# A change to a kernel

A Trainium2 kernel in raw Bass. Each change is traced through the code before it is run; then its result is given, and at the end why.

## The inputs

From the reference program:

~~~python
D_MODEL = 1024
BATCH = 1
SEQ = 512
DEPTH = 1
DEC_BATCH = 8
DEC_SEQ = 4
PAST_LEN = 4096
PAGE_SIZE = 128
D_CONV = D_MODEL
CONV_WIDTH = 31
CONV_BUF = CONV_WIDTH - 1
M_HEADS = 4
D_M = 2 * D_MODEL
DV = D_M // M_HEADS
DK = DV // 2
D_QK = M_HEADS * DK
D_FF = 4 * D_MODEL
CHUNK = 128
EPS = 1e-6
FGATE_BIAS_INIT = 3.0
IN_SIZES = (D_CONV, D_CONV, D_QK, D_QK, D_M, D_M, M_HEADS, M_HEADS, D_MODEL, D_MODEL)
D_IN = sum(IN_SIZES)
kernel_name = "conformer_mlstm_gated_hybrid_step"
_drawn_inputs = setup_inputs
def setup_inputs(seed: int = 0) -> dict:
    key = jax.random.key(seed)
    ks = jax.random.split(key, 32)
    nrm = jax.random.normal
    f32 = jnp.float32
    x_prompt = nrm(ks[0], (BATCH, SEQ, D_MODEL), f32)
    x_sample = nrm(ks[1], (DEC_BATCH, DEC_SEQ, D_MODEL), f32)
    state_conv = nrm(ks[2], (DEPTH, DEC_BATCH, CONV_BUF, D_CONV), f32)
    state_C = 0.1 * nrm(ks[3], (DEPTH, DEC_BATCH, M_HEADS, DV, DK), f32)
    state_n = 0.5 * nrm(ks[4], (DEPTH, DEC_BATCH, M_HEADS, DK), f32)
    state_m = nrm(ks[5], (DEPTH, DEC_BATCH, M_HEADS), f32)
    def gain(k, n):
        return 1.0 + 0.05 * nrm(k, (DEPTH, n), f32)
    f_start = sum(IN_SIZES[:7])
    b_in = 0.02 * nrm(ks[8], (DEPTH, D_IN), f32)
    b_in = b_in.at[:, f_start:f_start + M_HEADS].add(FGATE_BIAS_INIT)
    return {
        "x_prompt": x_prompt,
        "x_sample": x_sample,
        "state_conv": state_conv,
        "state_C": state_C,
        "state_n": state_n,
        "state_m": state_m,
        "g_pre_mix": gain(ks[6], D_MODEL),
        "w_in": nrm(ks[7], (DEPTH, D_MODEL, D_IN), f32) * D_MODEL ** -0.5,
        "b_in": b_in,
        "w_dw": nrm(ks[9], (DEPTH, CONV_WIDTH, D_CONV), f32) * CONV_WIDTH ** -0.5,
        "b_dw": 0.02 * nrm(ks[10], (DEPTH, D_CONV), f32),
        "g_cln": gain(ks[11], D_CONV),
        "b_cln": 0.02 * nrm(ks[12], (DEPTH, D_CONV), f32),
        "w_conv_out": nrm(ks[13], (DEPTH, D_CONV, D_MODEL), f32) * D_CONV ** -0.5,
        "g_mh": gain(ks[14], D_M),
        "w_m_out": nrm(ks[15], (DEPTH, D_M, D_MODEL), f32) * D_M ** -0.5,
        "w_o": nrm(ks[16], (DEPTH, D_MODEL, D_MODEL), f32) * D_MODEL ** -0.5,
        "g_post_mix": gain(ks[17], D_MODEL),
        "g_pre_ff": gain(ks[18], D_MODEL),
        "w_ff1": nrm(ks[19], (DEPTH, D_MODEL, D_FF), f32) * D_MODEL ** -0.5,
        "b_ff1": 0.02 * nrm(ks[20], (DEPTH, D_FF), f32),
        "w_ff2": nrm(ks[21], (DEPTH, D_FF, D_MODEL), f32) * D_FF ** -0.5,
        "b_ff2": 0.02 * nrm(ks[22], (DEPTH, D_MODEL), f32),
        "g_post_ff": gain(ks[23], D_MODEL),
    }
def setup_inputs(seed=0):
    import zlib
    import numpy as np
    out = dict(_drawn_inputs(seed))
    spreads = {}
    factors = {'b_cln': 5.042, 'b_ff1': 4.228, 'b_ff2': 6.01}
    for name, (base, spread) in spreads.items():
        noise = np.random.default_rng([zlib.crc32(name.encode()), seed]).standard_normal(out[name].shape)
        drawn = base * np.exp(spread * noise) if base else spread * noise
        out[name] = __import__('jax').numpy.asarray(drawn.astype(out[name].dtype))
    for name, factor in factors.items():
        out[name] = (out[name] * factor).astype(out[name].dtype)
    return out
~~~

## The kernel

This version passes the check below. Parts that the changes do not touch are left out, as marked.

~~~python
import concourse.bass as bass
from concourse import mybir
from contextlib import ExitStack
P = 128
D_MODEL = 1024
KT = D_MODEL // P
SEQ = 512
DEC_B, DEC_T = 8, 4
NS = DEC_B * DEC_T
TT = SEQ + NS
FRONT = 256
BACK = TT - FRONT
PARTS = ((0, FRONT), (FRONT, TT))
WIDTH = 31
# ... lines 15 to 17 left out
HEADS = 4
DV, DK = 512, 256
VT, QT = DV // P, DK // P
ST = SEQ // P
EPS = 1e-6
RING = 4
C_RING = 4
HID = 16
PERHEAD = 2 * QT + 2 * VT
# ... lines 27 to 30 left out
C_MEM = C_CONV + KT
C_OUT = C_MEM + 2 * KT
C_FF = C_OUT + KT
# ... lines 34 to 41 stand in the diff
S_HEAD = KT
S_GATE = S_HEAD + HEADS * USES_HEAD
# ... lines 44 to 53 left out
    COLS[_name] = _at
    _at += _n
# ... lines 56 to 66 stand in the diff
        self.n, self.off = 0, 0
    def loop(self, i, per):
# ... lines 69 to 72 left out
    def add(self):
        self.n += 1
        return self.off + self.n
def hybrid_layer(nc, xT, wstream, w_gates, cols, b_gates, b_v, w_dw, hist, c_in, n_in, m_in,
# ... lines 77 to 83 left out
    with ctx:
        cursor = [4224]
        def at(name, shape, dt, where=None):
            size = 4
            for n in shape[1:]:
                size *= n
            size = (size + 31) // 32 * 32
            where_ = cursor[0] if where is None else where
            t = nc.alloc_sbuf_tensor_at(name, shape, dt, offset=where_)
            if where is None:
                cursor[0] += size
            assert max(cursor[0], where_ + size) <= 229344, (name, cursor[0])
            return t
# ... lines 97 to 100 left out
        wdw = at("wdw", [P, KT, WIDTH], f32)
        ones = at("ones", [P, P], f32)
        ident = at("ident", [P, P], f32)
        causal = at("causal", [P, P], f32)
        causal_s = at("causal_s", [NS, DEC_B, DEC_T], f32)
        own = at("own", [NS, DEC_B], f32)
        nold = at("nold", [P, HEADS, QT, DEC_B], f32)
        nnew = at("nnew", [P, HEADS, QT, DEC_B], f32)
        npn = at("npn", [P, HEADS, QT], f32)
        eps = at("eps", [P, 1], f32)
# ... lines 111 to 117 stand in the diff
        ahi = at("ahi", [P, KT, TT], f32r)
        alo = at("alo", [P, KT, TT], f32r)
        mhi = at("mhi", [P, 2 * KT, TT], f32r, xa0)
        hm0 = cursor[0]
# ... lines 122 to 129 left out
        u0 = cursor[0]
        u = at("u", [P, KT, UCOLS], f32)
        y = at("y", [P, KT, TT], f32, u0)
        tmp0 = cursor[0]
        vtok = at("vtok", [P, ST + 1, DV], f32)
# ... lines 135 to 141 stand in the diff
        kT = at("kT", [P, QT, TT], f32)
        hb = at("hb", [P, N_ROW], f32)
        wkp = at("wkp", [P, ST], f32)
        bv = at("bv", [P, DV], f32, cursor[0])
        hr = at("hr", [P, 2, SEQ], f32)
        sg = at("sg", [P, TT], f32, cursor[0])
        sqh = at("sqh", [P, 2, SEQ], f32)
# ... lines 149 to 166 stand in the diff
        row = {}
        for name in ("ig", "fg", "ex", "B", "a", "M", "one"):
# ... lines 169 to 174 left out
        assert rw + 64 <= hs0 + DV * 4
# ... lines 176 to 188 left out
        psum = [ctx.enter_context(nc.psum_tensor(f"product{s}", [P, 2, 512], f32)) for s in range(2)]
        side = ctx.enter_context(nc.psum_tensor("side", [P, 4, 512], f32))
# ... lines 191 to 194 left out
        def sem(name):
            return ctx.enter_context(nc.semaphore(name))
# ... lines 197 to 200 left out
        c_loaded = [sem(f"c_loaded{s}") for s in range(C_RING)]
        c_saved = [sem(f"c_saved{s}") for s in range(C_RING)]
# ... lines 203 to 205 left out
        ready = [sem(f"ready{s}") for s in range(2)]
        drained = [sem(f"drained{s}") for s in range(2)]
        pool_step, dve_step, ex_ready = sem("pool_step"), sem("dve_step"), sem("ex_ready")
# ... lines 209 to 212 left out
        gw_hi, gw_lo, gates_ready, fx_ready, ln_ready, rex_ready, rex_done, rows_ready, rowT_ready, rowT_used = (
# ... lines 214 to 217 left out
        st_ready, w_diag, w_ready, pt_ready = sem("st_ready"), sem("w_diag"), sem("w_ready"), sem("pt_ready")
        expm_ready, wkp_ready, vs_hi, vs_all, kh_ready, ops_ready = (sem(n) for n in (
            "expm_ready", "wkp_ready", "vs_hi", "vs_all", "kh_ready", "ops_ready"))
        den_ready, den_abs, sden_ready, sden_abs = sem("den_ready"), sem("den_abs"), sem("sden_ready"), sem("sden_abs")
        snum_ready, hs_ready, hs_sq, hs_var, hs_std, hs_norm, hst_ready, hst_used = (sem(n) for n in (
# ... lines 223 to 225 left out
        kl_ready, kst_ready = sem("kl_ready"), sem("kst_ready")
# ... lines 227 to 234 left out
        def c(name, j):
            return col[:, bass.ds(COLS[name] + j, 1)]
        def tile(buf, j, lo=0, n=TT):
            return buf[:, bass.ds(j, 1), lo:lo + n]
        def wait_filled(eng, h, name):
# ... lines 240 to 242 left out
            else:
                eng.wait_ge(ready[s], len(BY_SLOT[s]) * h + (BY_SLOT[s].index(name) + 1))
            return s
# ... lines 246 to 251 stand in the diff
            return across(psum[s][:, :, :], lo, hi).rearrange("p (a t) -> p a t", a=1)
        @block.sync
        def _(sp):
# ... lines 255 to 264 left out
            sp.dma_start(nold[:, :, :, :], n_in).then_inc(const_in, 16)
            def load(first, last):
                with sp.Fori(first, last) as i:
                    for s in range(2):
                        sp.wait_ge(lo_done, 2 * i + (s - 1))
                        sp.dma_start(wraw[:, s, :, :],
                                     stream[bass.ds(i, 1), s, :, :, :].rearrange("a p k m -> p (a k) m")).then_inc(raw_in[s], 16)
# ... lines 272 to 285 left out
        def _(pool):
            pool.memset(eps[:, :], EPS).then_inc(pool_step, 1)
            pool.memset(ones[:, :], 1.0).then_inc(pool_step, 1)
            pool.memset(ident[:, :], 0.0).then_inc(pool_step, 1)
            pool.memset(causal[:, :], 0.0).then_inc(pool_step, 1)
            pool.memset(causal_s[:, :, :], 0.0).then_inc(pool_step, 1)
            pool.memset(own[:, :], 1.0).then_inc(pool_step, 1)
            pool.memset(u[:, :, 0:HIST], 0.0).then_inc(pool_step, 1)
            pool.memset(qm[:, :, :], 0.0).then_inc(pool_step, 1)
            pool.memset(row["one"][:, :], 1.0).then_inc(pool_step, 1)
            pool.wait_ge(pool_step, 9)
            pool.affine_select(out=ident[:, :], in_=ident[:, :], compare_op=ALU.not_equal, fill=1.0, base=0,
                               pattern=[[-1, P]], channel_multiplier=1).then_inc(pool_step, 1)
            pool.affine_select(out=causal[:, :], in_=causal[:, :], compare_op=ALU.is_ge, fill=-1e30, base=0,
                               pattern=[[1, P]], channel_multiplier=-1).then_inc(pool_step, 1)
            pool.affine_select(out=causal_s[:, :, :], in_=causal_s[:, :, :], compare_op=ALU.is_ge, fill=-1e30, base=0,
                               pattern=[[DEC_T, DEC_B], [1, DEC_T]], channel_multiplier=-1).then_inc(pool_step, 1)
            pool.wait_ge(pool_step, 12)
            pool.affine_select(out=causal_s[:, :, :], in_=causal_s[:, :, :], compare_op=ALU.is_ge, fill=-1e30, base=0,
                               pattern=[[-DEC_T, DEC_B], [0, DEC_T]], channel_multiplier=1).then_inc(pool_step, 1)
            pool.affine_select(out=own[:, :], in_=own[:, :], compare_op=ALU.is_ge, fill=0.0, base=0,
                               pattern=[[-DEC_T, DEC_B]], channel_multiplier=1).then_inc(pool_step, 1)
# ... lines 308 to 313 stand in the diff
            pool.wait_ge(rows_ready, 1)
            pool.dma_start(rows_dram, rout[:, :]).then_inc(rows_out, 16)
            pool.dma_start(m_p, rout[:, R_M + SEQ - 1:R_M + SEQ]).then_inc(small_saved, 16)
            pool.dma_start(m_s, rout[:, R_M + SEQ:R_M + TT]).then_inc(small_saved, 16)
            pool.wait_ge(rows_out, 16)
            c_in5 = c_in.rearrange("(h b) p k v -> h b p k v", h=HEADS)
            c_s5 = c_s.rearrange("(h b) p k v -> h b p k v", h=HEADS)
            def rows_load(h):
# ... lines 322 to 341 stand in the diff
                apart(pool)
# ... lines 343 to 350 stand in the diff
            for ct in range(KT):
                pool.dma_start(conv_p[:, ct, :], u[:, ct, SEQ:SEQ + HIST]).then_inc(conv_saved, 16)
                src = u[:, ct, HIST + SEQ:].rearrange("p (b r) -> p b r", r=SROW)[:, :, DEC_T:SROW]
                pool.dma_start(conv_s[:, ct, :, :], src).then_inc(conv_saved, 16)
# ... lines 355 to 363 stand in the diff
                bias_load(h + 1)
            states(HEADS - 1)
# ... lines 366 to 371 left out
            for n in range(2):
                for j in range(1, KT, 2):
                    pool.wait_ge(y_scaled, KT * n + j + 1)
                    if n == 0:
                        pool.tensor_tensor(yc[:, j, :], y[:, j, :], sgm[:, j, :], ALU.add).then_inc(x1_ready[1], 1)
                    else:
                        pool.tensor_tensor(y[:, j, :], y[:, j, :], yc[:, j, :], ALU.add).then_inc(out_ready[1], 1)
        @block.scalar
        def _(act):
# ... lines 381 to 424 left out
            def sample_operands():
                act.wait_ge(opnd_lo, KT)
                for q, part in enumerate((ahi, alo)):
                    act.activation(asmp[:, :, q, :], part[:, :, SEQ:TT].bitcast(f32), ACT.Copy).then_inc(asmp_ready, 1)
            def glu(i, after={}):
                for k in range(4):
                    hi(i, 4, k + 3)
                    if k % 2 == 0:
                        j = 2 * i + k // 2
                        act.wait_ge(chunk_done, 4 * i + k + 1)
                        if k > 0:
                            act.wait_ge(drained[1], j)
                        act.activation(sg[:, :].rearrange("p (a t) -> p a t", a=1), slot(0), ACT.Sigmoid,
                                       bias=c("b_ug", j)).then_inc(drained[0], 1)
                    for step in after.get(k, ()):
                        step()
                act.wait_ge(drained[1], 2 * i + 2)
# ... lines 442 to 446 left out
            act.wait_ge(rowT_ready, 1)
            for s in range(ST + 1):
# ... lines 449 to 456 stand in the diff
                def was_drained(name):
                    wait_drained(act, h, name)
                def split(k):
                    hi(h, PERHEAD, C_HEAD + k)
                split(3)
# ... lines 462 to 468 stand in the diff
                    act.activation(pt[:, PT_AT[s] + P:PT_AT[s] + SEQ - P * s], hb[:, R_NEGM + P * (s + 1):R_NEGM + SEQ],
                                   ACT.Exp, bias=acol[:, s, bass.ds(h, 1)]).then_inc(w_ready, 1)
                split(5)
                s = use("k0")
                act.activation(kT[:, 0:1, :], slot(s), ACT.Identity, bias=c("b_k", 2 * h)).then_inc(drained[s], 1)
                split(6)
                split(7)
                s = use("k1")
                act.activation(kT[:, 1:2, :], slot(s), ACT.Identity, bias=c("b_k", 2 * h + 1)).then_inc(drained[s], 1)
                act.wait_ge(w_diag, 5 * h + 5)
                apart(act)
# ... lines 480 to 486 stand in the diff
                act.wait_ge(kh_ready, h + 1)
                act.wait_ge(kl_ready, h + 1)
# ... lines 489 to 496 stand in the diff
                    for q in (2 * half, 2 * half + 1):
                        act.activation(kw[:, q, :], side[:, half, DK * (q % 2):DK * (q % 2 + 1)], ACT.Copy,
                                       scale=wkp[:, q:q + 1]).then_inc(kt_used, 1)
                split(8)
                was_drained("v4")
                act.activation(vst[0:NS, :], vtok[0:NS, ST, :], ACT.Copy).then_inc(vs_hi, 1)
                act.activation(vst[64:96, :], vtok[0:NS, ST, :], ACT.Copy).then_inc(vs_all, 1)
                split(9)
                split(10)
                for k in range(VT):
                    split(11 + k)
                    s = use(f"o{k}")
                    act.activation(tile(hm, 4 * h + k), slot(s), ACT.Sigmoid, bias=c("b_o", 4 * h + k)).then_inc(drained[s], 1)
                    if k == 0:
# ... lines 511 to 535 stand in the diff
                act.activation(sqacc[:, :], sqacc[:, :], ACT.Exp, scale=-0.5).then_inc(std_ready, 1)
            act.wait_ge(head_done, HEADS)
            act.wait_ge(cst_saved, 16 * HEADS)
            for s in range(C_RING):
                act.wait_ge(c_saved[s], 16 * (DEC_B // C_RING) * HEADS)
            with act.Fori(0, KT // 4) as i:
                for k in range(4):
# ... lines 543 to 545 left out
                    act.activation(tile(sgm, j), slot(k % 2), ACT.Sigmoid, bias=c("b_gm", j)).then_inc(drained[k % 2], 1)
# ... lines 547 to 622 left out
        def _(dve):
            V = nc.vector
            st = Steps()
            def mark(ins):
                ins.then_inc(dve_step, 1)
                return st.add()
# ... lines 629 to 694 left out
            def gate_max():
# ... lines 696 to 700 left out
                for t in range(1, DEC_T):
                    dve.wait_ge(dve_step, n)
                    n = mark(V.tensor_tensor(seq("M")[:, :, t], seq("M")[:, :, t - 1], seq("a")[:, :, t], ALU.max))
                dve.wait_ge(dve_step, n)
            def gate_rows():
                dve.wait_ge(dve_step, st.n)
# ... lines 707 to 712 left out
                V.tensor_tensor(rout[:, R_WK:R_DEC].rearrange("h (b t) -> h b t", t=DEC_T), seq("a"),
                                seq("M")[:, :, DEC_T - 1:DEC_T].broadcast_to([HEADS, DEC_B, DEC_T]), ALU.subtract).then_inc(rex_ready, 1)
                V.tensor_tensor(rout[:, R_DEC:N_ROW], m0[:, :], last, ALU.subtract).then_inc(rex_ready, 1)
            def gate_done():
                dve.wait_ge(rex_done, 1)
                dve.wait_ge(dve_step, st.n)
                V.tensor_copy(row["one"][:, 0:4], row["one"][:, 4:8]).then_inc(rows_ready, 1)
            glu(0)
            glu(1, {0: (gate_logits,), 1: (gate_decay,), 2: (gate_max,), 3: (gate_rows,)})
# ... lines 722 to 732 stand in the diff
                def use(name):
                    return wait_filled(dve, h, name)
# ... lines 735 to 738 left out
                def taps(first, last):
                    for tap in range(first, last):
                        for q in range(2):
                            w = wdw[:, bass.ds(2 * h + q, 1), tap].rearrange("p a -> p (a)")
                            src = tile(u, 2 * h + q, tap, SEQ)
                            sum_ = accp[:, q:q + 1, :]
                            if tap == 0:
                                ins = V.tensor_scalar(sum_, src, w, c("b_dw", 2 * h + q), ALU.mult, ALU.add)
                            else:
                                dve.wait_ge(dve_step, conv_at[q])
                                ins = V.scalar_tensor_tensor(sum_, src, w, sum_, ALU.mult, ALU.add)
                            conv_at[q] = mark(ins)
# ... lines 751 to 755 left out
                def sample_sum(q, n):
                    dve.wait_ge(dve_step, n)
# ... lines 758 to 760 left out
                s = use("q0")
                V.tensor_scalar(qT[:, 0:1, :], slot(s), c("b_q", 2 * h), DK ** -0.5, ALU.add, ALU.mult).then_inc(drained[s], 1)
                taps(0, 2)
                split(4)
                s = use("q1")
                V.tensor_scalar(qT[:, 1:2, :], slot(s), c("b_q", 2 * h + 1), DK ** -0.5, ALU.add, ALU.mult).then_inc(drained[s], 1)
                dve.wait_ge(hb_in, 16 * h + 16)
# ... lines 768 to 787 stand in the diff
                was_drained("k1")
                n = 0
                for kk in range(QT):
                    n = mark(V.tensor_tensor(kn[:, kk, :], kT[:, kk, SEQ:TT], hb[:, R_WK:R_DEC], ALU.mult))
                for kk in range(QT):
                    n = mark(V.tensor_tensor(nd[:, kk, :], nold[:, hh, kk, :].rearrange("p a b -> p (a b)"), hb[:, R_DEC:N_ROW], ALU.mult))
                dve.wait_ge(dve_step, n)
                for kk in range(QT):
                    n = mark(V.tensor_reduce(kr[:, kk, :], kn[:, kk, :].rearrange("p (b t) -> p b t", t=DEC_T), X, ALU.add))
                dve.wait_ge(dve_step, n)
                for kk in range(QT):
                    V.tensor_tensor(nnew[:, hh, kk, :].rearrange("p a b -> p (a b)"), nd[:, kk, :], kr[:, kk, :], ALU.add).then_inc(nn_ready, 1)
                taps(4, 5)
                dve.wait_ge(bv_in, 16 * h + 16)
                for s_ in range(ST + 1):
                    s = use(f"v{s_}")
                    if s_ < ST:
                        V.tensor_tensor(vtok[:, s_, :], psum[s][:, 0, :], bv[:, :], ALU.add).then_inc(drained[s], 1)
                    else:
                        n = mark(V.tensor_tensor(vtok[0:NS, ST, :], psum[s][0:NS, 0, :], bv[0:NS, :], ALU.add))
                        dve.wait_ge(dve_step, n)
                        V.tensor_tensor(vtok[0:NS, ST, :], psum[s][NS:2 * NS, 0, :], vtok[0:NS, ST, :], ALU.add).then_inc(drained[s], 1)
                    if s_ == 0:
                        s = use("kts")
                        V.tensor_scalar(kws[:, :], psum[s][0:NS, 0, 0:DK], wkcol[:, hh], None, ALU.mult).then_inc(drained[s], 1)
# ... lines 813 to 816 left out
                    elif s_ < ST:
                        if s_ == 3:
                            dve.wait_ge(dve_step, sums_at)
                        n = sample_products(s_ - 2)
                        taps(*V_TAPS[s_])
# ... lines 822 to 824 left out
                V.tensor_tensor(vst[NS:2 * NS, :], vtok[0:NS, ST, :], vst[0:NS, :].bitcast(f32), ALU.subtract).then_inc(ops_ready, 1)
                taps(15, 17)
                dve.wait_ge(st_ready, 5 * h + 5)
# ... lines 828 to 861 stand in the diff
                    V.tensor_tensor(hr[:, k % 2, :], psum[s][:, 0, :], rden[:, :], ALU.mult).then_inc(drained[s], 1)
                    was_drained(f"pv{k}")
                    d = tile(hm, 4 * h + k, 0, SEQ)
                    n = mark(V.tensor_tensor(d, d, hr[:, k % 2:k % 2 + 1, :], ALU.mult))
                    if k >= 1:
                        dve.wait_ge(hsq_ready, VT * h + (k + 1))
# ... lines 868 to 877 stand in the diff
                for q in range(2):
                    mark(V.tensor_copy(tile(u, 2 * h + q, 0, SEQ), accp[:, q:q + 1, :]))
                    m = mark(V.tensor_scalar(tile(u, 2 * h + q, SEQ, NS), accs[:, q:q + 1, :], c("b_dw", 2 * h + q), None, ALU.add))
                dve.wait_ge(hst_ready, h + 1)
                for k in range(VT):
                    d = tile(hm, 4 * h + k, SEQ, NS)
                    V.scalar_tensor_tensor(d, side[:, 3:4, NS * k:NS * (k + 1)], c("g_mh", 4 * h + k), d, ALU.mult,
                                           ALU.mult).then_inc(hst_used, 1)
                dve.wait_ge(std_ready, h + 1)
                dve.wait_ge(dve_step, m)
                apart(dve)
                for k in range(VT):
                    d = tile(hm, 4 * h + k, 0, SEQ)
                    ins = V.scalar_tensor_tensor(d, d, c("g_mh", 4 * h + k), sqacc[:, :].rearrange("p (a t) -> p a t", a=1), ALU.mult, ALU.mult)
# ... lines 892 to 1004 left out
        def _(pe):
            def mm(out, lhsT, rhs, start, stop, check=False):
                return pe.matmul(out, lhsT, rhs, start=start, stop=stop, skip_group_check=check)
            def part(s, w, xhi, xlo, kt, first=True, last=True, x_at=0):
# ... lines 1009 to 1065 left out
            for s in range(ST + 1):
                n_ = P if s < ST else NS
                pe.transpose(side[0:n_, 3, 4 * s:4 * s + 4], row["a"][:, P * s:P * s + n_], ident[0:4, 0:4])
# ... lines 1069 to 1074 stand in the diff
                    free(n % 2, USES_HEAD * h + (S_HEAD + n // 2))
                    return n % 2
                def was_drained(name):
                    wait_drained(pe, h, name)
                def chunk(name, k):
                    w = ring(h, PERHEAD, C_HEAD + k)
                    s = use(name)
                    product(s, w, ahi, alo).then_inc(chunk_done, 1)
                for k, name in enumerate(("q0", "q1", "k0", "k1")):
# ... lines 1084 to 1113 left out
                for q in range(1, ST):
                    s = use(f"v{q}")
                    values(q, range(4)).then_inc(ready[s], 1)
                s = use("v4")
                for kt in range(KT):
                    both = asmp[:, kt, :, :].rearrange("p a t -> p (a t)")
                    for a in (whi, wlo):
                        ins = mm(psum[s][0:2 * NS, 0, :].rearrange("p (c m) -> p c m", m=P), both, a[:, :, kt, :],
# ... lines 1122 to 1125 left out
                for q in range(ST + 1):
                    bank, at_ = ST_AT[q]
                    n_, w_ = (P, SEQ - P * q) if q < ST else (NS, NS)
                    for kk in range(QT):
# ... lines 1130 to 1135 stand in the diff
                        pe.wait_ge(pt_ready, 5 * h + 5)
                        pe.wait_ge(ops_ready, 5 * h + 5)
                        pe.wait_ge(kst_ready, 3 * DEC_B * (h + 1))
# ... lines 1139 to 1185 stand in the diff
                free(k % 2, 2 * i + (s0 + k // 2))
                product(k % 2, w, xhi, xlo, arrive=arrive).then_inc(chunk_done, 1)
            for k in range(4):
                alternate(0, k, C_GATE, S_GATE, ahi, alo)
                if k == 1:
                    pe.wait_ge(conv_ready, 1)
                    for j in range(KT):
                        for g in range(2):
                            ins = mm(piece(side[:, 2:4, :], g), ones[:, :], u[:, j, slice(*PARTS[g])], j == 0, j == KT - 1)
# ... lines 1195 to 1278 left out
    ins = dict(
        xT=tokens.T.reshape(KT, P, TT).transpose(1, 0, 2), wstream=wstream, w_gates=w_gates, cols=cols, b_gates=b_gates,
        b_v=bi[o_v:o_o].reshape(HEADS, DV), w_dw=arr(w_dw)[0].T.reshape(KT, P, WIDTH).transpose(1, 0, 2),
        hist=arr(state_conv)[0].transpose(2, 0, 1).reshape(KT, P, DEC_B, HIST).transpose(1, 0, 2, 3),
        c_in=arr(state_C)[0].transpose(1, 0, 3, 2).reshape(HEADS * DEC_B, QT, P, DV).transpose(0, 2, 1, 3),
        n_in=arr(state_n)[0].reshape(DEC_B, HEADS, QT, P).transpose(3, 1, 2, 0),
# ... lines 1285 to 1305 left out
~~~

## The check

Each version is built for the chip and then run in the instruction-level simulator with its race detector on. The run must end, and the outputs must be finite and agree with the reference within bounds. A version can fail by a data race, a semaphore race, a deadlock, NaN or inf, wrong values, a read of memory that it has not written, or a refusal by the build. The simulator fills memory that was never written with NaN and refuses most reads of bytes that still belong to an earlier tile.

## Change 1, to the kernel above

~~~diff
--- before.py
+++ after.py
@@ -34,8 +34,8 @@
 PERHALF = HID + 2 * KT
 N_CHUNKS = C_FF + 2 * PERHALF
 USES = ["q0", "q1", "k0", "k1", "v0", "kts", "v1", "v2", "v3", "v4",
-        "o0", "cu0", "cu1", "o1", "cu2", "cu3", "o2", "cu4", "cu5", "o3", "cu6", "cu7",
-        "pv0", "pv1", "pv2", "pv3", "cc01", "cc23"]
+        "o0", "cu0", "cu1", "o1", "cu2", "cu3", "o2", "o3",
+        "cu4", "pv0", "cu5", "pv1", "cc01", "cu6", "pv2", "cu7", "pv3", "cc23"]
 USES_HEAD = len(USES) // 2
 BY_CHUNK = {"q0": 0, "q1": 1, "k0": 2, "k1": 3, "v4": 7, "o0": 8, "o1": 9, "o2": 10, "o3": 11}
 BY_SLOT = [[n for n in USES[s::2] if n not in BY_CHUNK] for s in range(2)]
@@ -56,11 +56,14 @@
 N_COLS = _at
 R_NEGM, R_M, R_WINTER, R_WK, R_DEC = 0, TT, 2 * TT, 2 * TT + NS, 2 * TT + 2 * NS
 N_ROW = R_DEC + DEC_B
-PT_AT = [0, 512, 896, 1152, 1280]
-N_PT = 1280 + NS
+PT_AT = [0, 512, 896, 1152]
+N_PT = 1280
+ORDER = [0, 2, 4, 6, 1, 3, 5, 7]
+QUAD = 4
+APART = NS + NS // QUAD
 ST_AT = [(0, 0), (1, 0), (2, 0), (1, 384), (2, 256)]
 V_TAPS = [(5, 8), (8, 11), (11, 13), (13, 15)]
-C_TAPS = [(17, 19), (19, 19), (19, 21), (21, 22), (22, 24), (24, 25), (25, 26), (26, 27)]
+O_TAPS = [(17, 18), (18, 20), (20, 24), (24, 27)]
 DVE_PER_HEAD = 88
 class Steps:
     def __init__(self):
@@ -111,7 +114,8 @@
         warm = at("warm", [P, 1], f32)
         acol = at("acol", [P, ST + 1, HEADS], f32)
         wkcol = at("wkcol", [NS, HEADS], f32)
-        mcol = at("mcol", [NS, HEADS], f32)
+        mcol = at("mcol", [P, HEADS], f32)
+        sel = at("sel", [P, NS], f32)
         asmp = at("asmp", [P, KT, 2, NS], f32r, cursor[0])
         rst = at("rst", [P, TT], f32)
         xa0 = cursor[0]
@@ -135,7 +139,7 @@
         pt = at("pt", [P, N_PT], f32)
         kw = at("kw", [P, ST, DK], f32)
         hs0 = cursor[0]
-        hs = at("hs", [NS, DV], f32)
+        hs = at("hs", [P, DV], f32)
         kwh = at("kwh", [NS, DK], f32r, hs0)
         kwl = at("kwl", [NS, DK], f32, hs0 + DK * 4)
         qT = at("qT", [P, QT, TT], f32)
@@ -149,18 +153,19 @@
         swin = at("swin", [P, DEC_B, DEC_T, WIDTH], f32, cursor[0] - 2 * SEQ * 4)
         sqacc = at("sqacc", [P, SEQ], f32)
         rden = at("rden", [P, SEQ], f32)
-        qm = at("qm", [P, QT, DEC_B * 36], f32)
-        qn = at("qn", [P, QT, NS], f32)
-        kn = at("kn", [P, QT, NS], f32)
+        qm = at("qm", [P, QT, DEC_B * NS], f32)
+        qn = at("qn", [P, QT, P], f32)
+        pts = at("pts", [NS, P], f32)
         nd = at("nd", [P, QT, DEC_B], f32)
         kr = at("kr", [P, QT, DEC_B], f32)
         kws = at("kws", [NS, DK], f32, cursor[0])
-        hsq = at("hsq", [NS, DV], f32, cursor[0])
+        hsq = at("hsq", [P, DV], f32, cursor[0])
         cst = at("cst", [P, VT, DK], f32, cursor[0])
         kst = at("kst", [96, DEC_B, DK], f32r)
         vst = at("vst", [96, DV], f32r)
-        sst = at("sst", [NS, 8], f32)
+        sst = at("sst", [P, 8], f32)
         accp = at("accp", [P, 2, SEQ], f32)
+        kn = at("kn", [P, QT, NS], f32, cursor[0])
         accs = at("accs", [P, 2, NS], f32)
         crg = at("crg", [P, C_RING, QT, DV], f32)
         rw = tmp0
@@ -246,6 +251,12 @@
         def wait_drained(eng, h, name):
             n = USES.index(name)
             eng.wait_ge(drained[n % 2], USES_HEAD * h + (S_HEAD + n // 2 + 1))
+        def spread(ap):
+            return bass.AP(ap.tensor, ap.offset, [ap.ap[0], [APART, QUAD], [1, NS // QUAD]])
+        def by_quad(ap):
+            return ap.rearrange("p (j c) -> p j c", j=QUAD)
+        def own_columns(ap):
+            return bass.AP(ap.tensor, ap.offset, [ap.ap[0], [NS + DEC_T, DEC_B], [1, DEC_T]])
         def apart(eng):
             eng.nop(nofuse=True)
         def slot(s, lo=0, hi=TT):
@@ -308,6 +319,13 @@
             pool.wait_ge(pool_step, 14)
             pool.affine_select(out=own[:, :], in_=own[:, :], compare_op=ALU.is_ge, fill=0.0, base=DEC_T - 1,
                                pattern=[[DEC_T, DEC_B]], channel_multiplier=-1).then_inc(pool_step, 1)
+            pool.memset(qn[:, :, :], 0.0).then_inc(pool_step, 1)
+            pool.memset(pts[:, :], 0.0).then_inc(pool_step, 1)
+            pool.memset(sel[:, :], 0.0).then_inc(pool_step, 1)
+            for j in range(QUAD):
+                pool.wait_ge(pool_step, 18 + j)
+                pool.affine_select(out=sel[:, :], in_=sel[:, :], compare_op=ALU.not_equal, fill=1.0, base=-NS * j,
+                                   pattern=[[-1, NS]], channel_multiplier=1).then_inc(pool_step, 1)
             for ct in range(KT):
                 dst = u[:, ct, HIST + SEQ:].rearrange("p (b r) -> p b r", r=SROW)[:, :, 0:HIST]
                 pool.dma_start(dst, hist[:, ct, :, :]).then_inc(hist_in, 16)
@@ -322,20 +340,23 @@
                 pool.dma_start(hb[:, :], rows_dram[bass.ds(h, 1), :].broadcast_to([P, N_ROW])).then_inc(hb_in, 16)
             def bias_load(h):
                 pool.dma_start(bv[:, :], b_v[bass.ds(h, 1), :].broadcast_to([P, DV])).then_inc(bv_in, 16)
-            def state_load(h, b):
-                s = b % C_RING
+            def state_load(h, n):
+                s, b = n % C_RING, ORDER[n]
                 pool.dma_start(crg[:, s, :, :], c_in5[bass.ds(h, 1), b, :, :, :].rearrange("a p k v -> p (a k) v")).then_inc(c_loaded[s], 16)
-            def state_saved(h, b):
-                pool.wait_ge(c_saved[b % C_RING], 16 * (DEC_B // C_RING) * h + 16 * (b // C_RING + 1))
+            def state_saved(h, n):
+                pool.wait_ge(c_saved[n % C_RING], 16 * (DEC_B // C_RING) * h + 16 * (n // C_RING + 1))
             def states(h):
-                for b in range(DEC_B):
-                    wait_drained(pool, h, f"cu{b}")
+                for n, b in enumerate(ORDER):
+                    wait_drained(pool, h, f"cu{n}")
                     apart(pool)
-                    s = b % C_RING
+                    s = n % C_RING
                     pool.dma_start(c_s5[bass.ds(h, 1), b, :, :, :].rearrange("a p k v -> p (a k) v"), crg[:, s, :, :]).then_inc(c_saved[s], 16)
-                    if 1 <= b and b - 1 + C_RING < DEC_B:
-                        state_saved(h, b - 1)
-                        state_load(h, b - 1 + C_RING)
+                    if 1 <= n < C_RING:
+                        state_saved(h, n - 1)
+                        state_load(h, n - 1 + C_RING)
+                    if n == C_RING - 1:
+                        state_saved(h, n)
+                        state_load(h, n + C_RING)
             def prompt_state(h):
                 for name in ("cc01", "cc23"):
                     wait_drained(pool, h, name)
@@ -343,8 +364,8 @@
                 pool.dma_start(c_p[bass.ds(h, 1), :, :, :].rearrange("a v p k -> p (a v) k"), cst[:, :, :]).then_inc(cst_saved, 16)
             rows_load(0)
             bias_load(0)
-            for b in range(C_RING):
-                state_load(0, b)
+            for n in range(C_RING):
+                state_load(0, n)
             pool.wait_ge(u_done, KT)
             pool.wait_ge(drained[1], KT)
             pool.wait_ge(hist_in, 16 * KT)
@@ -355,9 +376,9 @@
             with pool.Fori(0, HEADS - 1) as h:
                 states(h)
                 rows_load(h + 1)
-                for b in range(C_RING):
-                    state_saved(h, b + DEC_B - C_RING)
-                    state_load(h + 1, b)
+                for n in range(C_RING):
+                    state_saved(h, n + DEC_B - C_RING)
+                    state_load(h + 1, n)
                 prompt_state(h)
                 pool.wait_ge(cst_saved, 16 * h + 16)
                 pool.wait_ge(head_done, h + 1)
@@ -449,8 +470,10 @@
                 n = P if s < ST else NS
                 act.activation(acol[0:n, s, :], side[0:n, 3, 4 * s:4 * s + 4], ACT.Copy).then_inc(rowT_used, 1)
             act.activation(wkcol[:, :], side[0:NS, 3, 20:24], ACT.Copy).then_inc(rowT_used, 1)
-            act.activation(mcol[:, :], side[0:NS, 3, 24:28], ACT.Exp, scale=-1.0).then_inc(rowT_used, 1)
+            for j in range(QUAD):
+                act.activation(mcol[NS * j:NS * (j + 1), :], side[0:NS, 3, 24:28], ACT.Exp, scale=-1.0).then_inc(rowT_used, 1)
             act.wait_ge(const_in, 48)
+            act.wait_ge(pool_step, 22)
             with act.Fori(0, HEADS) as h:
                 def use(name):
                     return wait_filled(act, h, name)
@@ -462,7 +485,7 @@
                 split(4)
                 act.wait_ge(hb_in, 16 * h + 16)
                 act.activation(hb[:, R_M:R_M + SEQ], hb[:, R_M:R_M + SEQ], ACT.Exp, scale=-1.0).then_inc(expm_ready, 1)
-                act.wait_ge(rowT_used, ST + 3)
+                act.wait_ge(rowT_used, ST + 6)
                 act.activation(wkp[:, :], acol[:, 0:ST, bass.ds(h, 1)].rearrange("p s a -> p (s a)"), ACT.Exp,
                                bias=hb[:, R_NEGM + SEQ - 1:R_NEGM + SEQ]).then_inc(wkp_ready, 1)
                 for s in range(ST - 1):
@@ -480,7 +503,7 @@
                 for s in range(ST):
                     d = pt[:, PT_AT[s]:PT_AT[s] + P]
                     act.activation(d, d, ACT.Exp, bias=acol[:, s, bass.ds(h, 1)]).then_inc(w_ready, 1)
-                d = pt[0:NS, PT_AT[ST]:N_PT]
+                d = spread(pts[:, :])
                 act.activation(d, d, ACT.Exp, bias=acol[0:NS, ST, bass.ds(h, 1)]).then_inc(w_ready, 1)
                 was_drained("kts")
                 act.activation(kwh[:, :], kws[:, :], ACT.Copy).then_inc(kh_ready, 1)
@@ -489,8 +512,8 @@
                 apart(act)
                 for q in range(3):
                     part = kwl[:, :] if q == 2 else kwh[:, :].bitcast(f32)
-                    for b in range(DEC_B):
-                        act.activation(kst[NS * q:NS * (q + 1), b, :], part, ACT.Copy, scale=own[:, b:b + 1]).then_inc(kst_ready, 1)
+                    for n, b in enumerate(ORDER):
+                        act.activation(kst[NS * q:NS * (q + 1), n, :], part, ACT.Copy, scale=own[:, b:b + 1]).then_inc(kst_ready, 1)
                 act.wait_ge(wkp_ready, h + 1)
                 for half in range(2):
                     act.wait_ge(kt_ready, 2 * h + (half + 1))
@@ -511,25 +534,28 @@
                         act.wait_ge(den_ready, h + 1)
                         act.activation(rden[:, :], side[:, 0, :], ACT.Abs).then_inc(den_abs, 1)
                         act.wait_ge(sden_ready, h + 1)
-                        act.activation(sst[:, 0:1], side[0:NS, 2, 0:1], ACT.Abs).then_inc(sden_abs, 1)
+                        act.activation(sst[:, 0:1], side[:, 2, 0:1], ACT.Abs).then_inc(sden_abs, 1)
                 act.wait_ge(hs_ready, h + 1)
                 act.activation(hsq[:, :], hs[:, :], ACT.Square, accum_out=sst[:, 2:3]).then_inc(hs_sq, 1)
+                def state_out(half):
+                    s = use(("cc01", "cc23")[half])
+                    act.activation(cst[:, 2 * half:2 * half + 2, :].rearrange("p a k -> p (a k)"), psum[s][:, 0, :],
+                                   ACT.Copy).then_inc(drained[s], 1)
                 for k in range(VT):
                     was_drained(f"pv{k}")
                     if k == 3:
                         act.wait_ge(hsum_ready, 3 * h + 1)
                     dst = sqacc[:, :] if k == 0 else sqh[:, k % 2, :]
                     act.activation(dst, hr[:, k % 2, :], ACT.Square).then_inc(hsq_ready, 1)
-                act.wait_ge(hs_sq, h + 1)
-                act.activation(sst[:, 3:4], sst[:, 2:3], ACT.Ln, bias=eps[0:NS, :], scale=1.0 / DV).then_inc(hs_var, 1)
+                    if k == 1:
+                        act.wait_ge(hs_sq, h + 1)
+                        state_out(0)
+                act.activation(sst[:, 3:4], sst[:, 2:3], ACT.Ln, bias=eps[:, :], scale=1.0 / DV).then_inc(hs_var, 1)
                 act.wait_ge(hs_var, h + 1)
                 act.activation(sst[:, 4:5], sst[:, 3:4], ACT.Exp, scale=-0.5).then_inc(hs_std, 1)
                 act.wait_ge(np_ready, h + 1)
                 act.activation(npn[:, bass.ds(h, 1), :], side[:, 2:3, P:P + QT], ACT.Copy).then_inc(np_used, 1)
-                for half in range(2):
-                    s = use(("cc01", "cc23")[half])
-                    act.activation(cst[:, 2 * half:2 * half + 2, :].rearrange("p a k -> p (a k)"), psum[s][:, 0, :],
-                                   ACT.Copy).then_inc(drained[s], 1)
+                state_out(1)
                 act.wait_ge(ss_ready, h + 1)
                 act.activation(sqacc[:, :], side[:, 1, :], ACT.Ln, bias=eps[:, :], scale=1.0 / DV).then_inc(var_ready, 1)
                 act.wait_ge(var_ready, h + 1)
@@ -722,11 +748,12 @@
             glu(2, {2: (gate_done,)})
             glu(3)
             dve.wait_ge(hist_in, 16 * KT)
-            dve.wait_ge(rowT_used, ST + 3)
+            dve.wait_ge(rowT_used, ST + 6)
             dve.wait_ge(rows_out, 16)
             dve.wait_ge(small_saved, 32)
             dve.wait_ge(u_done, KT)
             dve.wait_ge(drained[1], KT)
+            dve.wait_ge(pool_step, 22)
             with dve.Fori(0, HEADS) as h:
                 st.loop(h, DVE_PER_HEAD)
                 hh = bass.ds(h, 1)
@@ -768,20 +795,21 @@
                 for s in range(ST):
                     V.tensor_tensor(pt[:, PT_AT[s]:PT_AT[s] + P], hb[:, R_NEGM + P * s:R_NEGM + P * (s + 1)], causal[:, :],
                                     ALU.add).then_inc(w_diag, 1)
-                V.tensor_tensor(pt[0:NS, PT_AT[ST]:N_PT], hb[0:NS, R_NEGM + SEQ:R_NEGM + TT],
-                                causal_s[:, :, :].rearrange("s b t -> s (b t)"), ALU.add).then_inc(w_diag, 1)
+                V.tensor_tensor(spread(pts[:, :]), by_quad(hb[0:NS, R_NEGM + SEQ:R_NEGM + TT]),
+                                by_quad(causal_s[:, :, :].rearrange("s b t -> s (b t)")), ALU.add).then_inc(w_diag, 1)
                 was_drained("q0")
                 was_drained("q1")
-                qd = [qm[:, kk, :].rearrange("p (b c) -> p b c", c=36)[:, :, 0:DEC_T] for kk in range(QT)]
+                qd = [own_columns(qm[:, kk, :]) for kk in range(QT)]
                 for kk in range(QT):
                     V.tensor_tensor(qd[kk], qT[:, kk, SEQ:TT].rearrange("p (b t) -> p b t", t=DEC_T),
                                     hb[:, R_WINTER:R_WK].rearrange("p (b t) -> p b t", t=DEC_T), ALU.mult).then_inc(ops_ready, 1)
                 split(5)
                 dve.wait_ge(ops_ready, 5 * h + 2)
                 for kk in range(QT):
-                    V.tensor_tensor(qn[:, kk, :].rearrange("p (b t) -> p b t", t=DEC_T), qd[kk],
-                                    nold[:, hh, kk, :].rearrange("p a (b c) -> p (a b) c", c=1).broadcast_to([P, DEC_B, DEC_T]),
-                                    ALU.mult).then_inc(ops_ready, 1)
+                    old = nold[:, hh, kk, :].rearrange("p a (j i c) -> p (a j) i c", j=QUAD, c=1)
+                    V.tensor_tensor(spread(qn[:, kk, :]).rearrange("p j (i t) -> p j i t", t=DEC_T),
+                                    qd[kk].rearrange("p (j i) t -> p j i t", j=QUAD),
+                                    old.broadcast_to([P, QUAD, DEC_B // QUAD, DEC_T]), ALU.mult).then_inc(ops_ready, 1)
                 split(6)
                 taps(2, 4)
                 split(7)
@@ -828,34 +856,42 @@
                 for s in range(ST + 1):
                     dve.wait_ge(w_ready, 8 * h + ST + s)
                     bank, at_ = ST_AT[s]
-                    n_, w_ = (P, SEQ - P * s) if s < ST else (NS, NS)
-                    d = pt[0:n_, PT_AT[s]:PT_AT[s] + w_]
-                    V.tensor_tensor(d, d, side[0:n_, bank, at_:at_ + w_], ALU.mult).then_inc(pt_ready, 1)
+                    if s < ST:
+                        w_ = SEQ - P * s
+                        d = pt[:, PT_AT[s]:PT_AT[s] + w_]
+                        V.tensor_tensor(d, d, side[:, bank, at_:at_ + w_], ALU.mult).then_inc(pt_ready, 1)
+                    else:
+                        d = spread(pts[:, :])
+                        V.tensor_tensor(d, d, by_quad(side[0:NS, bank, at_:at_ + NS]), ALU.mult).then_inc(pt_ready, 1)
                 split(9)
                 split(10)
+                def update(n):
+                    s = use(f"cu{n}")
+                    b = ORDER[n]
+                    V.scalar_tensor_tensor(crg[:, n % C_RING, :, :], crg[:, n % C_RING, :, :], hb[:, R_DEC + b:R_DEC + b + 1],
+                                           psum[s][:, :, :], ALU.mult, ALU.add).then_inc(drained[s], 1)
                 for k in range(VT):
                     split(11 + k)
                     if k == 0:
                         dve.wait_ge(den_abs, h + 1)
                         dve.wait_ge(expm_ready, h + 1)
-                        n = mark(V.tensor_tensor(rden[:, :], rden[:, :], hb[:, R_M:R_M + SEQ], ALU.max))
+                        rd = mark(V.tensor_tensor(rden[:, :], rden[:, :], hb[:, R_M:R_M + SEQ], ALU.max))
                         dve.wait_ge(sden_abs, h + 1)
-                        n2 = mark(V.tensor_tensor(sst[:, 0:1], sst[:, 0:1], mcol[:, hh], ALU.max))
-                    for b in (2 * k, 2 * k + 1):
-                        s = use(f"cu{b}")
-                        V.scalar_tensor_tensor(crg[:, b % C_RING, :, :], crg[:, b % C_RING, :, :], hb[:, R_DEC + b:R_DEC + b + 1],
-                                               psum[s][:, :, :], ALU.mult, ALU.add).then_inc(drained[s], 1)
-                        if b == 1:
-                            dve.wait_ge(dve_step, n2)
-                            n = mark(V.reciprocal(rden[:, :], rden[:, :]))
-                            n2 = mark(V.reciprocal(sst[:, 1:2], sst[:, 0:1]))
-                        else:
-                            taps(*C_TAPS[b])
+                        sd = mark(V.tensor_tensor(sst[:, 0:1], sst[:, 0:1], mcol[:, hh], ALU.max))
+                    if k < 2:
+                        update(2 * k)
+                        update(2 * k + 1)
+                    taps(*O_TAPS[k])
+                    if k == 1:
+                        dve.wait_ge(dve_step, sd)
+                        rd = mark(V.reciprocal(rden[:, :], rden[:, :]))
+                        sd = mark(V.reciprocal(sst[:, 1:2], sst[:, 0:1]))
                 dve.wait_ge(snum_ready, h + 1)
-                dve.wait_ge(dve_step, n2)
-                V.tensor_scalar(hs[:, :], side[0:NS, 3, :], sst[:, 1:2], None, ALU.mult).then_inc(hs_ready, 1)
-                dve.wait_ge(dve_step, n)
+                dve.wait_ge(dve_step, sd)
+                V.tensor_scalar(hs[:, :], side[:, 3, :], sst[:, 1:2], None, ALU.mult).then_inc(hs_ready, 1)
+                dve.wait_ge(dve_step, rd)
                 for k in range(VT):
+                    update(4 + k)
                     s = use(f"pv{k}")
                     if k >= 2:
                         dve.wait_ge(hsq_ready, VT * h + (k - 1))
@@ -868,10 +904,9 @@
                         if k >= 2:
                             dve.wait_ge(hsum_ready, 3 * h + (k - 1))
                         V.tensor_tensor(sqacc[:, :], sqacc[:, :], sqh[:, k % 2, :], ALU.add).then_inc(hsum_ready, 1)
-                taps(27, 29)
                 dve.wait_ge(hs_std, h + 1)
                 V.tensor_scalar(hs[:, :], hs[:, :], sst[:, 4:5], None, ALU.mult).then_inc(hs_norm, 1)
-                taps(29, WIDTH)
+                taps(27, WIDTH)
                 dve.wait_ge(conv_saved, 16 * 2 * KT)
                 dve.wait_ge(dve_step, conv_at[1])
                 apart(dve)
@@ -1069,6 +1104,7 @@
             pe.transpose(side[0:NS, 3, 20:24], rout[:, R_WK:R_DEC], ident[0:4, 0:4])
             pe.transpose(side[0:NS, 3, 24:28], rout[:, R_M + SEQ:R_M + TT], ident[0:4, 0:4]).then_inc(rowT_ready, 1)
             pe.wait_ge(asmp_ready, 2)
+            pe.wait_ge(pool_step, 22)
             with pe.Fori(0, HEADS) as h:
                 def use(name):
                     n = USES.index(name)
@@ -1130,6 +1166,35 @@
                         ins = mm(side[0:n_, bank, at_:at_ + w_], kT[:, kk, P * q:P * q + n_], qT[:, kk, P * q:P * q + w_],
                                  kk == 0, kk == QT - 1)
                     ins.then_inc(st_ready, 1)
+                def readout(i):
+                    for j in range(QUAD):
+                        n = QUAD * i + j
+                        pe.wait_ge(c_loaded[n % C_RING], 16 * (DEC_B // C_RING) * h + 16 * (n // C_RING + 1))
+                    for kk in range(QT):
+                        for j in range(QUAD):
+                            n = QUAD * i + j
+                            b = ORDER[n]
+                            ins = mm(side[NS * j:NS * (j + 1), 3, :], qm[:, kk, NS * b:NS * (b + 1)], crg[:, n % C_RING, kk, :],
+                                     False, i == 1 and kk == QT - 1)
+                    return ins
+                def outer(n):
+                    s = use(f"cu{n}")
+                    for kk in range(QT):
+                        ins = mm(psum[s][:, kk, :], kst[:, n, P * kk:P * (kk + 1)], vst[:, :], True, True)
+                    ins.then_inc(ready[s], 1)
+                def weighted(k):
+                    s = use(f"pv{k}")
+                    for q in range(ST):
+                        ins = mm(psum[s][:, 0, P * q:SEQ], vtok[:, q, P * k:P * (k + 1)], pt[:, PT_AT[q]:PT_AT[q] + SEQ - P * q],
+                                 q == 0, q == ST - 1)
+                    ins.then_inc(ready[s], 1)
+                def new_state(half):
+                    s = use(("cc01", "cc23")[half])
+                    for r in range(2):
+                        for q in range(ST):
+                            v = P * (2 * half + r)
+                            ins = mm(psum[s][:, 0, DK * r:DK * (r + 1)], vtok[:, q, v:v + P], kw[:, q, :], q == 0, q == ST - 1)
+                    ins.then_inc(ready[s], 1)
                 for k in range(VT):
                     chunk(f"o{k}", 8 + k)
                     if k == 0:
@@ -1139,47 +1204,38 @@
                         for q in range(ST):
                             ins = mm(side[:, 0, P * q:SEQ], ones[:, :], pt[:, PT_AT[q]:PT_AT[q] + SEQ - P * q], q == 0, q == ST - 1)
                         ins.then_inc(den_ready, 1)
-                        mm(side[0:NS, 2, 0:1], pt[0:NS, PT_AT[ST]:N_PT], ones[0:NS, 0:1], True, False)
+                        mm(side[:, 2, 0:1], pts[:, :], ones[0:NS, 0:1], True, False)
                         for kk in range(QT):
-                            ins = mm(side[0:NS, 2, 0:1], qn[:, kk, :], ones[:, 0:1], False, kk == QT - 1)
+                            ins = mm(side[:, 2, 0:1], qn[:, kk, :], ones[:, 0:1], False, kk == QT - 1)
                         ins.then_inc(sden_ready, 1)
-                        mm(side[0:NS, 3, :], pt[0:NS, PT_AT[ST]:N_PT], vtok[0:NS, ST, :], True, False)
-                    pe.wait_ge(vs_all, h + 1)
-                    for b in (2 * k, 2 * k + 1):
-                        pe.wait_ge(c_loaded[b % C_RING], 16 * (DEC_B // C_RING) * h + 16 * (b // C_RING + 1))
-                        for kk in range(QT):
-                            ins = mm(side[0:NS, 3, :], qm[:, kk, NS * b:NS * (b + 1)], crg[:, b % C_RING, kk, :], False,
-                                     b == DEC_B - 1 and kk == QT - 1)
-                        if b == DEC_B - 1:
-                            ins.then_inc(snum_ready, 1)
-                        s = use(f"cu{b}")
-                        for kk in range(QT):
-                            ins = mm(psum[s][:, kk, :], kst[:, b, P * kk:P * (kk + 1)], vst[:, :], True, True)
-                        ins.then_inc(ready[s], 1)
-                for k in range(VT):
-                    s = use(f"pv{k}")
-                    for q in range(ST):
-                        ins = mm(psum[s][:, 0, P * q:SEQ], vtok[:, q, P * k:P * (k + 1)], pt[:, PT_AT[q]:PT_AT[q] + SEQ - P * q],
-                                 q == 0, q == ST - 1)
-                    ins.then_inc(ready[s], 1)
+                        mm(side[:, 3, :], pts[:, :], vtok[0:NS, ST, :], True, False)
+                        readout(0)
+                    if k < 2:
+                        pe.wait_ge(vs_all, h + 1)
+                        outer(2 * k)
+                        outer(2 * k + 1)
+                readout(1).then_inc(snum_ready, 1)
+                outer(4)
+                weighted(0)
+                outer(5)
+                weighted(1)
+                new_state(0)
+                outer(6)
+                weighted(2)
+                outer(7)
+                weighted(3)
                 pe.wait_ge(sden_abs, h + 1)
                 for kk in range(QT):
                     for q in range(ST):
                         ins = mm(side[:, 2, P + kk:P + kk + 1], kw[:, q, P * kk:P * (kk + 1)], ones[:, 0:1], q == 0, q == ST - 1)
                 ins.then_inc(np_ready, 1)
-                for half in range(2):
-                    s = use(("cc01", "cc23")[half])
-                    for r in range(2):
-                        for q in range(ST):
-                            v = P * (2 * half + r)
-                            ins = mm(psum[s][:, 0, DK * r:DK * (r + 1)], vtok[:, q, v:v + P], kw[:, q, :], q == 0, q == ST - 1)
-                    ins.then_inc(ready[s], 1)
+                new_state(1)
                 pe.wait_ge(hsum_ready, 3 * h + 3)
                 mm(side[:, 1, :], ones[:, :], sqacc[:, :], True, True).then_inc(ss_ready, 1)
                 pe.wait_ge(hs_norm, h + 1)
                 apart(pe)
                 for k in range(VT):
-                    ins = pe.transpose(side[:, 3, NS * k:NS * (k + 1)], hs[:, P * k:P * (k + 1)], ident[0:NS, 0:NS])
+                    ins = mm(side[:, 3, NS * k:NS * (k + 1)], hs[:, P * k:P * (k + 1)], sel[:, :], True, True)
                 ins.then_inc(hst_ready, 1)
             def alternate(i, k, c0, s0, xhi, xlo, arrive=None):
                 w = ring(i, 4, c0 + k)
~~~

### Trace

1. The hunks, in order.
 - `USES` is re-ordered. `PT_AT`/`N_PT` lose the sample block. `ORDER`, `QUAD`, `APART`=40 and `O_TAPS` arrive.
 - `mcol` and `hs`/`hsq`/`sst` become 128 partitions. New `sel`, `pts`; `qn` is widened, `qm` shortened, `kn` placed over `accs`.
 - Helpers `spread`, `by_quad`, `own_columns`.
 - Pool: three memsets, four selects, and states in slot order `n`.
 - ACT: four `mcol` writes, `kst` indexed by n, and `state_out` split.
 - DVE: `pts`, `qn`, updates 4..7 moved into the pv loop.
 - PE: `readout` into four quadrants of side bank 3, a new product order, and transposes replaced by products with `sel`.

2. Product order. The new list numbers o0 10, cu0 11, cu1 12, o1 13, cu2 14, cu3 15, o2 16, o3 17, cu4 18, pv0 19, cu5 20, pv1 21, cc01 22, cu6 23, pv2 24, cu7 25, pv3 26, cc23 27: still 28. PE issues o0, outer 0, 1, o1, outer 2, 3, o2, o3, then 4, pv0, 5, pv1, cc01, 6, pv2, 7, pv3, cc23. That is the list exactly, so slot parity and `USES_HEAD` agree. Each slot is refilled only after the preceding drain, which keeps the mixed ACT/DVE `drained` counts serial.

3. Can the consumers block one another? cc01 (slot 0) needs cu5 drained by DVE at k=1. pv2 needs cc01 drained by ACT in `state_out(0)`, after ACT's k=1 square, which needs pv1 drained. DVE at k=1 waits for two squares, both issued before `state_out(0)`. At k=3 DVE needs cu7 (25, after cu6) and pv3 (26, after pv2); ACT's k=3 square needs `hsum_ready` 3h+1, given at DVE k=1. cc23 needs cu7 drained. `split(12)` on DVE follows update(1), whose outer precedes o1 on PE. No cycle.

4. State ring. Pool saves n=0; at n=1 it waits for save 0 and loads n=4; n=2 loads 5; n=3 loads 6 and, by the second `if`, 7. These need only cu0..cu3, which PE produces before `readout(1)`. For slot 3, h=0, n=7, the load count is 16·0+16·2=32, equal to the two loads. Does an update overwrite a state before it is read out? `readout(0)` precedes outer 0 on PE, and `readout(1)` precedes outer 4; DVE updates wait for those outers' `ready`. The Trainium skill's TensorE page says matmuls complete in program order, so this closes. Next-head loads wait for saves of n=4..7.

5. `hsq`, `cst` and `kws` sit on the start of `kst`. `hsq` is now written while outers 4..7 are pending: does it destroy their operand? `kst` takes 1024 bytes per n. `hsq` is 2048 bytes (n=0,1), `cst` 4096 bytes (n=0..3). Outers 4..7 read bytes 4096 to 8191. `hs_ready` follows updates 0..3, so outers 0..3 are done. `state_out(0)` follows `act.wait_ge(hs_sq, h + 1)`, ordering it after `hsq`. Indexing `kst` by n makes this disjoint.

6. Layout arithmetic. `spread` puts token c=8j+i at column 40j+i = 32j+c; the last is 127. `own_columns` puts batch b at 36b, or column 4b in its 32-column block; the last is 255 of 256. `readout(0)` sends b=0,2,4,6 to quadrants 0..3, `readout(1)` sends 1,3,5,7. Batch 2j or 2j+1 holds tokens 8j..8j+7, so quadrant j is right. `sel` is 1 where p-32j-c=0, so the final product sums rows c, 32+c, 64+c and 96+c, of which one holds the token.

7. Do the idle rows give NaN? `pts` and `qn` are zeroed and written only in spread columns; `qm` is zeroed too. Idle rows of bank 3 and of the denominator are 0. The max with `mcol` is positive, since all 128 rows hold exp(-m). The norm is exp(-0.5·ln(eps)), finite, times 0. Idle rows add zero.

8. Accumulation in bank 3. `mm(side[:, 3, :], pts[:, :], ..., True, False)` covers all quadrants, so bits are cleared and set everywhere. Each `readout` product adds in a 32-partition quadrant without a start. The Trainium skill's PSUM page makes bits per quadrant and column, and allows different column tiles in one bank at once. Starts 0/32/64/96 are listed as legal column tiles. The stop flag is given once in each quadrant. The skill does not say how a group check treats a wide start followed by quadrant adds; this stays a small risk.

9. Counts. Pool: 15 before, three memsets to 18, four selects to 22, with waits 18..21 between; consumers wait for 22. `rowT_used`: 5+1+4=10=`ST + 6`. DVE marks: taps still cover 17..27 and 27..31, and the rd/sd marks remain four, so 88 holds. An unseen PE wait on `rowT_used` could be smaller, but the head's products into bank 3 follow `ops_ready`, behind DVE's wait for 10.

10. `kn` over `accs`, both 256 bytes. The reduction of `kn` is followed by `dve.wait_ge(dve_step, n)` before the value phase; the last `accs` read is covered by the wait for `m`. Part of the body of `sample_sum` is left out, but the printed wait on `sums_at` comes later, in the value phase. `hs` shares bytes with `kwh`/`kwl`, which ACT finished reading before `kst_ready`, hence before the updates.

11. `hm` in the pv loop: the o0..o3 sigmoids must precede. o2 drains before cu4 is filled, o3 before pv0 is filled, o0 before cu1, o1 before cu3; DVE has waited for each of those fills. `hb` reload follows cu7's drain, and no later reader is printed.

12. Operand shapes. The `qn` product has free dims 4, 2, 4 on each operand, three dims, which the vector page's 3-D `tensor_tensor` layout names. `pts` operands are 4×8. Partition moves in `mcol` go 0 to 32j, all quadrant starts. Growth: sel +128, pt -128, qm -256, qn +768, pts +512, kn -256, in all +768 bytes; the total cannot be formed from the printed lines. The row assert loses 128 bytes of room, and its left-hand side is partly left out.

13. Weighing: no printed line leads to a fault. The riskiest access is `hsq`/`cst` written over `kst` while outers 4..7 still run, closed by the n-indexed layout and the waits on cu0..cu3. What remains is unseen space totals and the group check's view of quadrant accumulation. The forecast is a pass.

Verdict before the run: it passes the check (chance of passing: 77 in 100).

### Result

The version passed the check. It also gave the right result on a Trainium2 chip.

## Why change 1 passed

A near version failed with a data race:

~~~text
RaceCondition: Single-core race (core 0)
WRITE(hsq_105) without proper synchronization with prior op READ(kst_107) which is PE instruction #1412, but this WRITE is only synchronized with PE instructions through #1411.
Prior Instruction I-6143 :  PE Matmult wait:S[drained0]>=R[PE_tmp_6140] out=[dt.float32@product0_set:[[1024, 128], [1, 512]]] in=[dt.float32r@vst_108_set:[[512, 96], [1, 512]], dt.float32r@kst_107_set+256:[[2048, 96], [1, 128]]] start_tensor_calc=True stop_tensor_calc=True tile_size=(128, 128) tile_position=(0, 0) 
[cut]
~~~

From that version to this one:

~~~diff
--- before.py
+++ after.py
@@ -513,6 +513,6 @@
                 for q in range(3):
                     part = kwl[:, :] if q == 2 else kwh[:, :].bitcast(f32)
-                    for b in range(DEC_B):
-                        act.activation(kst[NS * q:NS * (q + 1), b, :], part, ACT.Copy, scale=own[:, b:b + 1]).then_inc(kst_ready, 1)
+                    for n, b in enumerate(ORDER):
+                        act.activation(kst[NS * q:NS * (q + 1), n, :], part, ACT.Copy, scale=own[:, b:b + 1]).then_inc(kst_ready, 1)
                 act.wait_ge(wkp_ready, h + 1)
                 for half in range(2):
@@ -1180,7 +1180,6 @@
                 def outer(n):
                     s = use(f"cu{n}")
-                    b = ORDER[n]
                     for kk in range(QT):
-                        ins = mm(psum[s][:, kk, :], kst[:, b, P * kk:P * (kk + 1)], vst[:, :], True, True)
+                        ins = mm(psum[s][:, kk, :], kst[:, n, P * kk:P * (kk + 1)], vst[:, :], True, True)
                     ins.then_inc(ready[s], 1)
                 def weighted(k):
~~~

The place most exposed is `kst`. `hsq` (2048 bytes) and `cst` (4096 bytes) start at the same offset as `kst`, whose blocks take 1024 bytes each. The change lets ACT write `hsq` while outers 4 to 7 are still to run, and the first half of `cst`, which follows `cc01`, while outers 6 and 7 are. `outer` now reads `kst[:, n, ...]` and ACT fills `kst` by `enumerate(ORDER)`, so those outers use bytes 4096 to 8191, clear of both tiles. Blocks 0 to 3 are finished earlier. DVE writes `hs` after `update(0)` to `update(3)` and after `snum_ready`, and ACT's `Square` waits on `hs_ready`.

The near version indexed `kst` by `b`. `ORDER[4]` is 1, so `outer(4)` read bytes 1024 to 2047, inside `hsq`. The message names that pair: `kst_107_set+256` is element 256, block 1, and `product0` is the slot of `cu4`, entry 18 of `USES`. "Only synchronized with PE instructions through #1411" fits `readout(1).then_inc(snum_ready, 1)`, with `outer(4)` issued next.

The deciding rule is in the code and the message: `hs_ready` orders ACT only behind the products up to `snum_ready`, so bytes that later products read must lie outside `hsq`.

The trace in hindsight. The forecast was right. Step 5 decided it: it asked whether `hsq` destroys the operand of outers 4 to 7 and closed this with byte ranges, the very fault of the near version. The pass settles the doubt of step 8 about the group check on a wide start followed by quadrant products, and the space totals that step 12 could not form. Step 9's unseen PE wait, step 10's `sample_sum` body and step 12's row assert rested on left-out lines. The chip's right result was a separate run.

To carry over. When a change reorders loop work and moves a write to a tile that shares bytes with an operand, list which blocks the still pending products read in the new order, and compare their bytes with the tile's.
